# A change to a kernel

A Trainium2 kernel in raw Bass. Each change is traced through the code before it is run; then its result is given, and at the end why.

## The inputs

From the reference program:

~~~python
D_MODEL = 1024
BATCH = 1
SEQ = 1024
DEPTH = 1
DEC_BATCH = 8
DEC_SEQ = 4
PAST_LEN = 1024
PAGE_SIZE = 128
N_HEADS = 8
HEAD_DIM = 64
KV_HEADS = 4
ATT_WIDTH = N_HEADS * HEAD_DIM
IDX_HEADS = 8
IDX_DIM = 64
TOPK_MAX = 256
Q_BLOCK = 128
HG_HEADS = 4
HG_KDIM = 128
HG_VDIM = 128
HG_KWIDTH = HG_HEADS * HG_KDIM
HG_VWIDTH = HG_HEADS * HG_VDIM
HG_CHUNK = 64
D_FF = 2816
ROPE_THETA = 10000.0
NORM_EPS = 1e-6
_SEGMENTS = (ATT_WIDTH, KV_HEADS * HEAD_DIM, KV_HEADS * HEAD_DIM,
             IDX_HEADS * IDX_DIM, IDX_DIM, IDX_HEADS,
             HG_KWIDTH, HG_KWIDTH, HG_VWIDTH, HG_VWIDTH,
             D_MODEL, D_MODEL)
IN_COLS = sum(_SEGMENTS)
kernel_name = 'hybrid_dsa_hgrn2_macaron_step'
F32 = jnp.float32
~~~

The reference program's inputs, by name, type and shape:

~~~text
x_prompt: float32 [1, 1024, 1024]
x_sample: float32 [8, 4, 1024]
cache_k: float32 [1, 80, 128, 4, 64]
cache_v: float32 [1, 80, 128, 4, 64]
cache_idx_k: float32 [1, 80, 128, 64]
state_hgrn: float32 [1, 8, 4, 128, 128]
page_table: int32 [8, 8]
hg_lower_bound: float32 [2, 512]
ffn1_norm: float32 [1, 1024]
ffn1_w_gate: float32 [1, 1024, 2816]
ffn1_w_up: float32 [1, 1024, 2816]
ffn1_w_down: float32 [1, 2816, 1024]
mix_norm: float32 [1, 1024]
w_in: float32 [1, 1024, 5704]
q_norm: float32 [1, 64]
k_norm: float32 [1, 64]
hg_norm: float32 [1, 128]
w_branch_attn: float32 [1, 512, 1024]
w_branch_hgrn: float32 [1, 512, 1024]
w_out: float32 [1, 1024, 1024]
ffn2_norm: float32 [1, 1024]
ffn2_w_gate: float32 [1, 1024, 2816]
ffn2_w_up: float32 [1, 1024, 2816]
ffn2_w_down: float32 [1, 2816, 1024]
~~~

## The kernel

This version passes the check below. Parts that the changes do not touch are left out, as marked.

~~~python
import math
from contextlib import ExitStack
import numpy as np
import concourse.bass as bass
from concourse import mybir
from concourse.bass import DynSlice
F32 = mybir.dt.float32
F32R = mybir.dt.float32r
I32 = mybir.dt.int32
ACT = mybir.ActivationFunctionType
ALU = mybir.AluOpType
AX = mybir.AxisListType
P = 128
D = 1024
KD = D // P
SEQ = 1024
TILES = SEQ // P
TT = TILES + 1
DB, DT = 8, 4
NS = DB * DT
T = SEQ + NS
CH = 352
# ... lines 23 to 35 left out
        self.blocks = ExitStack()
# ... lines 37 to 41 left out
        for sem in self.cleared:
# ... lines 43 to 46 left out
    def sb(self, name, shape, dt=F32, side=None, align=32):
        return self.stack.enter_context(self.nc.sbuf_tensor(f"{self.tag}_{name}", shape, dt, side=side, align_bytes=align))
    def ps(self, name, shape, dt=F32):
        return self.stack.enter_context(self.nc.psum_tensor(f"{self.tag}_{name}", shape, dt))
    def sem(self, name):
        self.sems.append(self.nc.alloc_semaphore(name=f"{self.tag}_{name}"))
        return self.sems[-1]
# ... lines 54 to 56 left out
        for sem in Scope.retired:
# ... lines 58 to 63 left out
def idle_products(nc, out, ident, count):
    for _ in range(count):
        nc.tensor.matmul(out, ident[:, :], ident[:, :], start=True, stop=True)
# ... lines 67 to 70 left out
def feed_forward(nc, tag, xT, hhi, hlo, gain, w_gate, w_up, w_down, ident, ones, x_in=None, gain_row=None, next_gain=None,
                 y_out=None, constants=None, x_out=None):
# ... lines 73 to 133 left out
        def bank(i, j):
            return j % 3 if next_gain is not None and isinstance(i, int) and i == LAST else j % 4
# ... lines 136 to 139 left out
            def load(i, u, wait=True):
                if wait:
                    sp.wait_ge(w_lo_done, 6 * i + u - RAW + 1)
                if u < 4:
                    src = (wg, wu)[u % 2][:, :, DynSlice((2 * i + u // 2) * P, P)]
                    dst = raw[:, u % RAW, :].rearrange("p (k f) -> p k f", k=KD)
                else:
                    src = wd[DynSlice(2 * i + u - 4, 1)].rearrange("a p n -> (a p) n")
                    dst = raw[:, u % RAW, :]
                sp.dma_start(dst, src).then_inc(raw_loaded[u % RAW], 16)
# ... lines 150 to 264 left out
            def inverse_root(e):
                w = size(e % NCH)
                act.wait_ge(var_ready, e - E0 + 1)
                if e > E0:
                    act.wait_ge(scaled, 2 * (e - E0))
                nc.scalar.activation(root[:, 0:w], var[:, 0:w], ACT.Ln).then_inc(logged, 1)
                act.wait_ge(logged, e - E0 + 1)
                nc.scalar.activation(root[:, 0:w], root[:, 0:w], ACT.Exp, scale=-0.5).then_inc(rooted, 1)
# ... lines 273 to 725 left out
HD = 64
HEADS, KV = 8, 4
# ... lines 728 to 767 left out
        turned = s.ps("turned", [P, 2, 4, P])
# ... lines 769 to 797 left out
            def load(c):
                if c >= 2:
                    sp.wait_ge(w_lo_done, c - 1)
                w, at = width(c), CHUNKS[c][1]
                sp.dma_start(raw[:, c % 2, :, 0:w], wv[:, :, at:at + w]).then_inc(w_loaded[c % 2], 16)
# ... lines 803 to 861 left out
            def turn(m):
                if m < 0 or m >= M or not turns(m):
                    return
                x = count(turns, m)
                if x >= 2:
                    pe.wait_ge(kept_done, x - 1)
                pe.wait_ge(out_done, m + 1)
                for b in range(1 if kind(m) == "ki" else 2):
                    last = nc.tensor.transpose(turned[:, x % 2, b, :], out[:, m % 4, b * P:(b + 1) * P], ident[:, :])
                last.then_inc(turn_done, 1)
# ... lines 872 to 995 left out
SLABS = TILES - 2 + 1
# ... lines 997 to 1000 left out
SW = PAST + DT
# ... lines 1002 to 1028 left out
        part = relus[:, 2, :]
        big = s.ps("big", [P, 6 * 512])
        turned = s.ps("turned", [P, 2, 512])
        q_in = s.sem("q_in")
# ... lines 1033 to 1038 left out
        zeroed, spread_done = s.sem("zeroed"), s.sem("spread_done")
# ... lines 1040 to 1042 left out
        head_scored, relu_done, head_added, masked = (s.sem("head_scored"), s.sem("relu_done"), s.sem("head_added"),
                                                      s.sem("masked"))
# ... lines 1045 to 1253 left out
        def sections(engine, body, peel_last=False):
# ... lines 1255 to 1382 left out
def attention(nc, mixed_d, masks, pages, first_pages_in, table, qT_d, kT_d, v_prompt, v_sample, cache_k, cache_v, causal, own,
# ... lines 1384 to 1386 left out
    with Scope(nc, "att") as s:
# ... lines 1388 to 1411 left out
        bias = s.sb("bias", [P, 2])
        mass = s.sb("mass", [P, 2, HEADS])
        share = s.sb("share", [P, HEADS])
        heads = s.sb("heads", [P, HEADS * HD])
        big = s.ps("big", [P, 6 * 512])
        turned = s.ps("turned", [P, 2, 512])
# ... lines 1418 to 1420 left out
        zeroed, spread_done = s.sem("zeroed"), s.sem("spread_done")
# ... lines 1422 to 1426 left out
        scored, masked, top_done, bias_done, exp_done = (s.sem("scored"), s.sem("masked"), s.sem("top_done"),
                                                         s.sem("bias_done"), s.sem("exp_done"))
# ... lines 1429 to 1433 left out
        new_stored = s.sem("new_stored")
        q_in = s.sem("q_in")
# ... lines 1436 to 1438 left out
        SCALE = HD ** -0.5
# ... lines 1440 to 1484 left out
            def load_q(t):
                if t:
                    sp.wait_ge(lo_done, t + 2)
                for half in range(2):
                    sp.dma_start(q_raw[half * HD:(half + 1) * HD, :, :],
                                 qT_d[:, :, t * P:(t + 1) * P].rearrange("b (e p) t -> p (b e) t", e=2)).then_inc(q_in, 16)
            def store(t):
                sp.wait_ge(out_kept, t + 1)
                sp.dma_start(mixed_d[0:4, :, t * P:(t + 1) * P].rearrange("b p t -> p b t"), tile_out[:, t % 2, :, :]
                             ).then_inc(stored[t % 2], 16)
# ... lines 1495 to 1652 left out
        def _(act):
# ... lines 1654 to 1670 left out
            for a in range(len(steps) + 5):
                if a < len(steps):
# ... lines 1673 to 1681 left out
                    nc.scalar.activation(probs[:, a % 3, 0:n], logits[:, a % 2, 0:n], ACT.Exp, bias=bias[:, a % 2:a % 2 + 1],
                                         scale=SCALE, accum_out=mass[:, t % 2, h:h + 1]).then_inc(exp_done, 1)
# ... lines 1684 to 1704 left out
        def _(dve):
# ... lines 1706 to 1740 left out
            for a in range(len(steps) + 5):
                if a >= 11 and (a - 3) % HEADS == 0:
# ... lines 1743 to 1750 left out
                    half = HEADS * HD // 2
# ... lines 1752 to 1770 left out
                if 2 <= a <= len(steps) + 1:
# ... lines 1772 to 1776 left out
                    nc.vector.tensor_copy(probsT[:, a % 2, 0:n, :],
                                          turned[:, 0, 0:n * P].rearrange("p (a b) -> p a b", b=P)).then_inc(low_ready, 1)
HG = 4
LEVELS = [64, 32, 16, 8, 4, 2, 1]
NL = len(LEVELS) + 1
LATE = NL - 2
# ... lines 1783 to 1788 stand in the diff
        eG = s.sb("eG", [P, T])
        q_in = s.sb("q_in", [P, T])
        kd = s.sb("kd", [P, T])
        kk = s.sb("kk", [P, T])
        tiny = s.sb("tiny", [P, 1])
        logf = s.sb("logf", [P, T])
# ... lines 1795 to 1805 stand in the diff
        new_st = s.sb("new_st", [P, DB, P])
        oT = s.sb("oT", [P, T])
        rec = s.sb("rec", [P, T])
        sq = s.sb("sq", [P, UW])
        var = s.sb("var", [P, UW])
# ... lines 1811 to 1817 stand in the diff
        omlb = s.sb("omlb", [P, HG])
        lmax = s.sb("lmax", [P, HG])
# ... lines 1820 to 1829 stand in the diff
            return [s.sem(f"{name}{u}") for u in range(2)]
        f_loaded, k_loaded, q_loaded, hv_loaded, gate_loaded = (two("f_loaded"), two("k_loaded"), two("q_loaded"),
                                                                two("hv_loaded"), two("gate_loaded"))
        st_loaded, bound_in, reset_in, masks_in, gain_in, own_in = (s.sem("st_loaded"), s.sem("bound_in"), s.sem("reset_in"),
                                                                     s.sem("masks_in"), s.sem("gain_in"), s.sem("own_in"))
        bound_step, bound_exp, bound_ready = s.sem("bound_step"), s.sem("bound_exp"), s.sem("bound_ready")
        f_ready, log_ready, G_ready, eG_ready = s.sem("f_ready"), s.sem("log_ready"), s.sem("G_ready"), s.sem("eG_ready")
# ... lines 1837 to 1843 stand in the diff
        own_ready, new_done, new_scaled, new_ready, new_stored = (s.sem("own_ready"), s.sem("new_done"), s.sem("new_scaled"),
                                                                  s.sem("new_ready"), s.sem("new_stored"))
        S_stored, rec_stored = s.sem("S_stored"), two("rec_stored")
        squared, summed, var_ready, logged, rooted, multiplied, factor_ready, root_ready, normed, rec_ready = (
            s.sem("squared"), s.sem("summed"), s.sem("var_ready"), s.sem("logged"), s.sem("rooted"), s.sem("multiplied"),
            s.sem("factor_ready"), s.sem("root_ready"), s.sem("normed"), s.sem("rec_ready"))
        block = s.block()
        UNITS = 2 * HG
        CHUNKS_OF = (range(0, TILES // 2), range(TILES // 2, TT))
        COLS = (slice(0, SEQ // 2), slice(SEQ // 2, T))
        WIDTH = (SEQ // 2, T - SEQ // 2)
        def wait(engine, sem, value):
            if not isinstance(value, int) or value > 0:
                engine.wait_ge(sem, value)
# ... lines 1858 to 1884 stand in the diff
            b = LEVELS[n - 1]
            return x.rearrange("p (n b) -> p n b", b=2 * b)[:, :, late * b:late * b + b]
        def span(n, u):
            lo = COLS[u].start
            return slice(lo, COLS[u].stop if LEVELS[n - 1] <= 2 else lo + SEQ // 2)
        def within(n, u):
            return slice(0, (span(n, u).stop - span(n, u).start) // 2)
        def side_by_side(n, u):
            lo = COLS[u].start // 2
            return slice(lo, lo + within(n, u).stop)
        def blocks(x, n):
            return x.rearrange("p (n b) -> p n b", b=LEVELS[n - 1])
# ... lines 1897 to 1904 stand in the diff
            def feat(b, h, u, dst, sem):
                sp.dma_start(dst[:, COLS[u]], feat_d[DynSlice(b + h, 1)][:, :, COLS[u]].rearrange("a p t -> (a p) t")
                             ).then_inc(sem[u], 16)
# ... lines 1908 to 1917 stand in the diff
                             hv_d[lo * P:lo * P + SEQ // 2, DynSlice(P * h, P)].rearrange("(n p) v -> p n v", p=P)
                             ).then_inc(hv_loaded[u], 16)
                if u == 1:
                    sp.dma_start(hv[0:NS, TILES, :], hv_d[SEQ:T, DynSlice(P * h, P)]).then_inc(hv_loaded[u], 16)
            def load_gate(h, u):
                wait(sp, rec_ready, 2 * h + u - 1)
                feat(4, h, u, gate, gate_loaded)
# ... lines 1925 to 1964 stand in the diff
            sp.wait_ge(S_stored, 16 * HG)
            sp.wait_ge(new_stored, 16 * HG)
        @block.gpsimd
        def _(pool):
# ... lines 1969 to 1979 left out
            def gated(h, u):
                V = 2 * h + u
# ... lines 1982 to 1995 stand in the diff
            refine(HG - 1, 1)
            gated(HG - 1, 1)
        @block.scalar
        def _(act):
# ... lines 2000 to 2003 left out
            def logs(h, u):
                U = 2 * h + u
# ... lines 2006 to 2015 stand in the diff
                wait(act, S_ready, TILES * (h - 1) + TILES // 2 * (u + 1))
                wait(act, q_in_ready, U - 1)
                if u == 1:
                    wait(act, new_scaled, h)
                nc.scalar.activation(eG[:, COLS[u]], G[:, COLS[u]], ACT.Exp).then_inc(eG_ready, 1)
            def decays(h, u, passes):
                U = 2 * h + u
                lo = COLS[u].start
                for n in passes:
                    act.wait_ge(dist_ready, LATE * U + max(n, 1))
                    if n == 0:
                        wait(act, kd_turned, chunks_through(h - 1, u))
                        if u == 1:
                            e = kd[:, SEQ:T]
                            nc.scalar.activation(e, e, ACT.Exp)
                        for c in range(TILES // 2):
                            end = lo + (c + 1) * P
# ... lines 2033 to 2039 stand in the diff
                            e = nc.scalar.activation(decay[:, 0, at:at + HD], G[:, x + HD:x + P], ACT.Exp,
                                                     bias=middle[:, u, c:c + 1])
                    else:
                        k = half(kL[:, n - 1, span(n, u)], n, 0)
# ... lines 2044 to 2046 left out
                    e.then_inc(decay_ready, 1)
            def square(h, u):
                V, w = 2 * h + u, WIDTH[u]
                act.wait_ge(o_kept, chunks_through(h, u))
                wait(act, root_ready, V)
                nc.scalar.activation(sq[:, 0:w], oT[:, COLS[u]], ACT.Square, scale=float(P) ** -0.5).then_inc(squared, 1)
            def inverse_root(h, u):
                V, w = 2 * h + u, WIDTH[u]
                act.wait_ge(var_ready, V + 1)
                wait(act, normed, V)
                nc.scalar.activation(root[:, 0:w], var[:, 0:w], ACT.Ln).then_inc(logged, 1)
                act.wait_ge(logged, V + 1)
                nc.scalar.activation(root[:, 0:w], root[:, 0:w], ACT.Exp, scale=-0.5).then_inc(rooted, 1)
            def keep_kd(h, n):
                w = P if n < TILES else NS
                act.wait_ge(kd_turned, TT * h + n + 1)
                if n >= 2:
                    act.wait_ge(st_done, TILES * h + n - 1)
                else:
                    wait(act, st_done, TILES * h)
                    wait(act, new_done, h)
                nc.scalar.activation(kdT[0:w, n % 2, :], kd_ps[0:w, 0:P], ACT.Copy).then_inc(kdT_ready, 1)
# ... lines 2069 to 2103 stand in the diff
        def _(dve):
            nc.vector.memset(tiny[:, :], 1.0e-37).then_inc(tiny_set, 1)
# ... lines 2106 to 2111 left out
            nc.vector.tensor_tensor(lsum[:, :], lexp[:, 0, :], lexp[:, 1, :], ALU.add).then_inc(bound_step, 1)
# ... lines 2113 to 2119 left out
            def forget(h, u):
                dve.wait_ge(f_loaded[u], 16 * h + 16)
                nc.vector.tensor_scalar(f[:, COLS[u]], f[:, COLS[u]], omlb[:, DynSlice(h, 1)], lb[:, DynSlice(h, 1)],
                                        ALU.mult, ALU.add).then_inc(f_ready, 1)
            def scan(h, u):
                U = 2 * h + u
                dve.wait_ge(log_ready, U + 1)
                wait(dve, eG_ready, U - 1)
                wait(dve, decay_ready, (LATE + 1) * (U - 1))
                dve.wait_ge(reset_in, 16)
                nc.vector.tensor_tensor_scan(G[:, COLS[u]], reset[:, COLS[u]], logf[:, COLS[u]], 0.0, ALU.mult, ALU.add
                                             ).then_inc(G_ready, 1)
                dve.wait_ge(G_ready, U + 1)
            def distances(h, u, passes):
                U = 2 * h + u
                lo = COLS[u].start
                for n in passes:
                    if n == 0:
# ... lines 2138 to 2140 left out
                        dve.wait_ge(kk_ready, U + 1)
                        if u:
                            wait(dve, kd_turned, chunks_through(h - 1, u))
                            ends = G[:, SEQ:T].rearrange("p (n b) -> p n b", b=DT)[:, :, DT - 1:DT]
                            nc.vector.tensor_tensor(kd[:, SEQ:T].rearrange("p (n b) -> p n b", b=DT),
                                                    kk[:, SEQ:T].rearrange("p (n b) -> p n b", b=DT),
                                                    ends.broadcast_to([P, DB, DT]), ALU.add)
                        starts = G[:, lo:lo + SEQ // 2].rearrange("p (c t) -> p c t", t=P)[:, :, HD - 1]
                        last = nc.vector.tensor_scalar(middle[:, u, :], starts, -1.0, None, ALU.mult)
                    else:
                        b = LEVELS[n - 1]
# ... lines 2152 to 2158 stand in the diff
            def carried_queries(h, u):
                U = 2 * h + u
                dve.wait_ge(eG_ready, U + 1)
                dve.wait_ge(q_loaded[u], 16 * h + 16)
                wait(dve, o_done, chunks_through(h - 1, u))
                nc.vector.tensor_tensor(q_in[:, COLS[u]], q[:, COLS[u]], eG[:, COLS[u]], ALU.mult
                                        ).then_inc(q_in_ready, 1)
            def queries(h, u, passes):
# ... lines 2167 to 2214 stand in the diff
                ends = eG[:, SEQ:T].rearrange("p (b j) -> p b j", j=DT)[:, :, DT - 1:DT]
                nc.vector.tensor_tensor(new_st[:, :, :], st[:, :, :], ends.broadcast_to([P, DB, P]), ALU.mult
                                        ).then_inc(new_scaled, 1)
            def new_states(h):
                dve.wait_ge(new_scaled, h + 1)
                dve.wait_ge(new_done, h + 1)
                for x in range(2):
                    st_x = new_st[:, 4 * x:4 * x + 4, :]
                    new = nc.vector.tensor_tensor(st_x, st_x, sum_ps[:, x, :].rearrange("p (a b) -> p a b", b=P), ALU.add)
                new.then_inc(new_ready, 1)
            def variance(h, u):
# ... lines 2226 to 2232 left out
                nc.vector.tensor_scalar(v, total, 1.0 / P, EPS, ALU.mult, ALU.add).then_inc(var_ready, 1)
            def factor(h, u):
                V, w = 2 * h + u, WIDTH[u]
                dve.wait_ge(multiplied, 2 * V + 2)
                nc.vector.tensor_scalar(tmp[:, 0:w], tmp[:, 0:w], -0.5, 1.5, ALU.mult, ALU.add).then_inc(factor_ready, 1)
            def norm(h, u):
                V, w = 2 * h + u, WIDTH[u]
                dve.wait_ge(root_ready, V + 1)
                wait(dve, rec_stored[u], 16 * h)
# ... lines 2242 to 2278 stand in the diff
            norm(HG - 1, 1)
        @block.tensor
        def _(pe):
# ... lines 2282 to 2303 stand in the diff
                    pe.wait_ge(own_ready, h + 1)
                    for x in range(2):
                        last = nc.tensor.matmul(sum_ps[:, x, :], kdT[0:NS, n % 2, :],
                                                own_v[:, 4 * x:4 * x + 4, :].rearrange("p a b -> p (a b)"),
                                                start=True, stop=True)
# ... lines 2309 to 2321 stand in the diff
                        last = nc.tensor.matmul(o[:, DT * b:DT * (b + 1)], st[:, b, :],
                                                q_in[:, SEQ + DT * b:SEQ + DT * (b + 1)], start=False, stop=(b == DB - 1))
                last.then_inc(o_done, 1)
            def sums(h, u):
# ... lines 2326 to 2363 stand in the diff
    wr = w_hgrn.rearrange("(k p) n -> p k n", p=P)
    halves = raw[:, u, :].rearrange("p (m k f) -> p m k f", m=2, k=4)
# ... lines 2366 to 2369 left out
    engine.dma_start(halves[:, 1, :, :], wr[:, :, DynSlice(n * P, P)]).then_inc(w_loaded[u], 16)
def merge(nc, xT, x_in, mixed_d, feat_d, w_attn, w_hgrn, w_out, raw, w_loaded, ident):
    RING = 3
    with Scope(nc, "merge") as s:
# ... lines 2374 to 2381 left out
        both = s.sb("both", [P, 2, CH])
        ps = s.ps("ps", [P, 2, 2, 512])
# ... lines 2384 to 2397 left out
        def pairs(engine, body):
# ... lines 2399 to 2446 left out
        def _(act):
            def hi(u):
# ... lines 2449 to 2579 left out
        ident = s.sb("ident", [P, P])
        ones = s.sb("ones", [P, P])
        table = s.sb("table", [1, DB * PAGES], I32)
        w_loaded, x_in = [s.sem(f"w_loaded{u}") for u in range(2)], s.sem("x_in")
# ... lines 2584 to 2589 left out
                xT = x1.sb("xT", [P, KD, T], align=512)
# ... lines 2591 to 2605 left out
                masks = mix.sb("masks", [P, SLABS, SW], mybir.dt.bfloat16)
# ... lines 2607 to 2613 left out
            xT = rear.sb("xT", [P, KD, T], align=512)
# ... lines 2615 to 2637 left out
    half = HD // 2
# ... lines 2639 to 2652 left out
    levels = np.concatenate([((s_ // (2 * b) == t_ // (2 * b)) & (s_ % (2 * b) < b))[:, row[row % (2 * b) >= b]] for b in LEVELS]
                            + [s_ == t_], 1)
# ... lines 2655 to 2683 left out
~~~

## The check

Each version is built for the chip and then run in the instruction-level simulator with its race detector on. The run must end, and the outputs must be finite and agree with the reference within bounds. A version can fail by a data race, a semaphore race, a deadlock, NaN or inf, wrong values, a read of memory that it has not written, or a refusal by the build. The simulator fills memory that was never written with NaN and refuses most reads of bytes that still belong to an earlier tile. The race detector takes semaphore waits and drains, with what follows from them, as order. Queue order serves between TensorE's matmuls and transposes, except in the row-tile case below; on another engine it does not order a compute instruction's write after an earlier compute instruction's read, whatever the distance. It also counts as data races, when nothing orders them, two engines on one PSUM bank and 32-partition quadrant, reads included; two matmuls from different row tiles of one tiling mode into one bank and quadrant; and two Pool instructions in which different Q7 cores both read or both write the same 16 partitions, the cores being counted from each operand's start partition. A wait on an engine's compute instruction covers its earlier compute instructions. Most reads of SBUF or PSUM bytes last written under another tensor's name are refused, padding included.

## Change 1, to the kernel above

~~~diff
--- before.py
+++ after.py
@@ -1783,6 +1783,8 @@
 UW = SEQ // 2 + NS
 def recurrence(nc, mixed_d, feat_d, hv_d, state_in, state_prompt, state_sample, bound, hg_gain, resets, level_masks, owner,
                ident, ones, xT, x_d, x_in, w_raw, load_first):
+    RING = 4
+    HALF_AT = (0, 4 * HD)
     with Scope(nc, "hg") as s:
         f = s.sb("f", [P, T])
         G = s.sb("G", [P, T])
@@ -1795,11 +1797,12 @@
         decay = s.sb("decay", [P, LATE, UW // 2])
         q = s.sb("q", [P, T])
         qL = s.sb("qL", [P, NL - 1, T // 2])
+        k_in = s.sb("k_in", [P, T])
         kL = s.sb("kL", [P, LATE + 1, T])
         hv = s.sb("hv", [P, TT, P])
         st = s.sb("st", [P, DB, P])
         gate = s.sb("gate", [P, T])
-        attn = s.sb("attn", [P, 3, P])
+        attn = s.sb("attn", [P, 3, HALF_AT[1] + (NL - 5) * HD + P])
         kdT = s.sb("kdT", [P, 2, P])
         S = s.sb("S", [P, 2, P])
         own_v = s.sb("own_v", [NS, DB, P])
@@ -1811,7 +1814,7 @@
         root = s.sb("root", [P, UW])
         middle = s.sb("middle", [P, 2, TILES // 2])
         reset = s.sb("reset", [P, T])
-        masks = s.sb("masks", [P, (NL - 1) * HD + P], I32)
+        masks = s.sb("masks", [P, (NL - 1) * HD + P])
         own = s.sb("own", [NS, DB])
         lb_in = s.sb("lb_in", [P, 2, HG])
         lb = s.sb("lb", [P, HG])
@@ -1820,10 +1823,10 @@
         lexp = s.sb("lexp", [P, 2, HG])
         lsum = s.sb("lsum", [P, HG])
         gain = s.sb("gain", [P, 2])
-        pairs = s.ps("pairs", [P, 3, 512])
-        o_ps = s.ps("o_ps", [P, 512])
-        kd_ps = s.ps("kd_ps", [P, 512])
-        st_ps = s.ps("st_ps", [P, 512])
+        pairs = s.ps("pairs", [P, RING, 512])
+        o_ps = s.ps("o_ps", [P, 2, 256])
+        turned = s.ps("turned", [P, 512])
+        kd_ps, st_ps, unread = turned[:, 0:P], turned[:, P:2 * P], turned[:, 2 * P:3 * P]
         sum_ps = s.ps("sum_ps", [P, 2, 512])
         tmp = sq
         def two(name):
@@ -1837,7 +1840,7 @@
         k_ready, q_in_ready, gain_ready = s.sem("k_ready"), s.sem("q_in_ready"), s.sem("gain_ready")
         dist_ready, decay_ready, qL_ready = s.sem("dist_ready"), s.sem("decay_ready"), s.sem("qL_ready")
         tiny_set, kk_logged, kk_ready = s.sem("tiny_set"), s.sem("kk_logged"), s.sem("kk_ready")
-        pairs_done, placed = s.sem("pairs_done"), s.sem("placed")
+        pairs_done, masked = s.sem("pairs_done"), s.sem("masked")
         zeroed = s.sem("zeroed")
         kd_turned, kdT_ready, o_done, o_kept = s.sem("kd_turned"), s.sem("kdT_ready"), s.sem("o_done"), s.sem("o_kept")
         st_done, S_ready = s.sem("st_done"), s.sem("S_ready")
@@ -1858,27 +1861,28 @@
         HALVES = 2 * TILES + 1
         def halves_through(h, n):
             return HALVES * h + min(2 * n + 2, HALVES)
-        def placed_through(h, i):
-            h, i = (h, i) if i >= 0 else (h - 1, HALVES + i)
-            return (4 * HALVES - 1) * h + min(4 * i + 4, 4 * HALVES - 1)
-        def bank(h, i):
-            return (HALVES * h + i) % 3
+        def masked_through(h, i):
+            return HALVES * h + i + 1
         def halves_of(n):
             return ((2 * n, 0), (2 * n + 1, 1)) if n < TILES else ((2 * n, 1),)
         def chunks_through(h, u):
             return TT * h + CHUNKS_OF[u][-1] + 1
         def heads(engine, unit):
             def both(h, first=False, last=False):
-                unit(h, 0, (h, 1), None if first else (h - 1, 1))
-                unit(h, 1, None if last else (h + 1, 0), (h, 0))
+                unit(h, 0, (h, 1), None if first else (h - 1, 1), None if last else (h + 1, 0))
+                unit(h, 1, None if last else (h + 1, 0), (h, 0), None if last else (h + 1, 1))
             both(0, first=True)
             with engine.Fori(1, HG - 1) as h:
                 both(h)
             both(HG - 1, last=True)
         def heads_one_by_one(unit):
             for h in range(HG):
-                unit(h, 0, (h, 1), (h - 1, 1) if h else None)
-                unit(h, 1, (h + 1, 0) if h + 1 < HG else None, (h, 0))
+                later = h + 1 < HG
+                unit(h, 0, (h, 1), (h - 1, 1) if h else None, (h + 1, 0) if later else None)
+                unit(h, 1, (h + 1, 0) if later else None, (h, 0), (h + 1, 1) if later else None)
+        def following(h, u, after):
+            ends = [(after[0], CHUNKS_OF[after[1]][0])] if after else [None]
+            return list(zip(CHUNKS_OF[u], [(h, n) for n in CHUNKS_OF[u][1:]] + ends))
         def tile(n):
             return slice(n * P, (n + 1) * P) if n < TILES else slice(SEQ, T)
         def half(x, n, late):
@@ -1897,8 +1901,7 @@
         def products_of(n, x):
             w = P if n < TILES else NS
             levels = range(1, 5) if x == 0 else range(5 if n < TILES else NL - 2, NL)
-            out = [(y, i * w // 2, w // 2) for i, y in enumerate(levels)]
-            return out + [(NL, len(out) * w // 2, w)] * x
+            return [(y, (y - 1) * HD - HALF_AT[x], w // 2) for y in levels] + [(NL, (NL - 1) * HD - HALF_AT[1], w)] * x
         @block.sync
         def _(sp):
             sp.dma_start(lb_in[:, :, :], bound).then_inc(bound_in, 16)
@@ -1908,10 +1911,14 @@
             def load_f(h, u):
                 wait(sp, qL_ready, (NL - 1) * (2 * h + u - 1))
                 feat(8, h, u, f, f_loaded)
-            def load(h, u):
+            def load_k(h, u):
+                wait(sp, kk_logged, 2 * h + u - 1)
+                wait(sp, k_ready, 2 * h + u - 1)
+                feat(12, h, u, k_in, k_loaded)
+            def load_q(h, u):
                 wait(sp, pairs_done, halves_through(h - 1, CHUNKS_OF[u][-1]))
-                feat(12, h, u, kL[:, LATE, :], k_loaded)
                 feat(0, h, u, q, q_loaded)
+            def load_hv(h, u):
                 wait(sp, o_done, chunks_through(h - 1, u))
                 lo = u * TILES // 2
                 sp.dma_start(hv[:, lo:lo + TILES // 2, :],
@@ -1925,40 +1932,49 @@
             def load_state(h):
                 wait(sp, o_done, TT * h)
                 sp.dma_start(st[:, :, :], state_in[DynSlice(h, 1)].rearrange("a k b v -> (a k) b v")).then_inc(st_loaded, 16)
-            def store(h, u, waited=False):
-                if not waited:
-                    sp.wait_ge(rec_ready, 2 * h + u + 1)
+            def store(h, u):
+                sp.wait_ge(rec_ready, 2 * h + u + 1)
                 sp.dma_start(mixed_d[DynSlice(h + 4, 1)][:, :, COLS[u]].rearrange("a p t -> (a p) t"), rec[:, COLS[u]]
                              ).then_inc(rec_stored[u], 16)
+            def store_new(h):
+                sp.wait_ge(new_ready, h + 1)
+                sp.dma_start(state_sample[DynSlice(h, 1)].rearrange("a k b v -> (a k) b v"), new_st[:, :, :]
+                             ).then_inc(new_stored, 16)
             load_f(0, 0)
+            load_k(0, 0)
             sp.dma_start(reset[:, :], resets).then_inc(reset_in, 16)
-            load(0, 0)
+            load_q(0, 0)
             load_f(0, 1)
-            sp.dma_start(masks[:, :], level_masks.bitcast(I32)).then_inc(masks_in, 16)
+            load_hv(0, 0)
+            load_k(0, 1)
+            sp.dma_start(masks[:, :], level_masks).then_inc(masks_in, 16)
             sp.dma_start(gain[:, 0:1], hg_gain).then_inc(gain_in, 16)
             sp.dma_start(own[:, :], owner).then_inc(own_in, 16)
-            load_state(0)
+            load_q(0, 1)
             load_gate(0, 0)
-            sp.dma_start(xT[:, :, :], x_d).then_inc(x_in, 16)
-            def unit(h, u, after, before):
+            def unit(h, u, after, before, beyond):
+                if u == 0 and before:
+                    store_new(h - 1)
+                if u == 0:
+                    load_state(h)
                 if after:
-                    load(*after)
-                if after:
-                    load_gate(*after)
-                if before:
-                    store(*before, waited=after is not None)
-                if not isinstance(h, int) or h + 1 < HG:
-                    load_f(h + 1, u)
+                    load_hv(*after)
+                if u == 0 and not before:
+                    sp.dma_start(xT[:, :, :], x_d).then_inc(x_in, 16)
+                if beyond:
+                    load_f(*beyond)
+                    load_k(*beyond)
+                    load_q(*beyond)
                 if u == 1:
                     sp.wait_ge(S_ready, TILES * h + TILES)
                     sp.dma_start(state_prompt[DynSlice(h, 1)].rearrange("a k v -> (a k) v"), S[:, 1, :]
                                  ).then_inc(S_stored, 16)
-                    sp.wait_ge(new_ready, h + 1)
-                    sp.dma_start(state_sample[DynSlice(h, 1)].rearrange("a k b v -> (a k) b v"), new_st[:, :, :]
-                                 ).then_inc(new_stored, 16)
-                    if after:
-                        load_state(h + 1)
-            heads(sp, unit)
+                if before:
+                    store(*before)
+                if after:
+                    load_gate(*after)
+            heads_one_by_one(unit)
+            store_new(HG - 1)
             store(HG - 1, 1)
             for u in range(2):
                 sp.wait_ge(rec_stored[u], 16 * HG)
@@ -1982,14 +1998,14 @@
                 pool.wait_ge(normed, V + 1)
                 pool.wait_ge(gate_loaded[u], 16 * h + 16)
                 nc.gpsimd.tensor_tensor(rec[:, COLS[u]], rec[:, COLS[u]], gate[:, COLS[u]], ALU.mult).then_inc(rec_ready, 1)
-            def unit(h, u, after, before):
+            def unit(h, u, after, before, beyond):
                 if before:
                     newton(*before)
                     refine(*before)
                     gated(*before)
             for n in range(1, LATE + 1):
-                nc.gpsimd.memset(half(kL[:, n - 1, 0:span(n, 1).stop], n, 1), 0.0)
-            nc.gpsimd.memset(attn[:, :, :], 0.0).then_inc(zeroed, 1)
+                last = nc.gpsimd.memset(half(kL[:, n - 1, 0:span(n, 1).stop], n, 1), 0.0)
+            last.then_inc(zeroed, 1)
             load_first(pool)
             heads(pool, unit)
             newton(HG - 1, 1)
@@ -2006,10 +2022,12 @@
                 act.wait_ge(f_ready, U + 1)
                 nc.scalar.activation(logf[:, COLS[u]], f[:, COLS[u]], ACT.Ln).then_inc(log_ready, 1)
                 act.wait_ge(k_loaded[u], 16 * h + 16)
-                nc.scalar.activation(kL[:, LATE, COLS[u]], kL[:, LATE, COLS[u]], ACT.Copy,
-                                     scale=omlb[:, DynSlice(h, 1)]).then_inc(k_ready, 1)
-                act.wait_ge(k_ready, U + 1)
-                nc.scalar.activation(kk[:, COLS[u]], kL[:, LATE, COLS[u]], ACT.Ln, bias=tiny[:, 0:1]).then_inc(kk_logged, 1)
+                nc.scalar.activation(kk[:, COLS[u]], k_in[:, COLS[u]], ACT.Ln, scale=omlb[:, DynSlice(h, 1)],
+                                     bias=tiny[:, 0:1]).then_inc(kk_logged, 1)
+            def scaled_keys(h, u):
+                wait(act, pairs_done, halves_through(h - 1, CHUNKS_OF[u][-1]))
+                nc.scalar.activation(kL[:, LATE, COLS[u]], k_in[:, COLS[u]], ACT.Copy, scale=omlb[:, DynSlice(h, 1)]
+                                     ).then_inc(k_ready, 1)
             def total_decay(h, u):
                 U = 2 * h + u
                 act.wait_ge(G_ready, U + 1)
@@ -2033,7 +2051,7 @@
                             e = nc.scalar.activation(kd[:, end - P:end], kk[:, end - P:end], ACT.Exp, bias=G[:, end - 1:end])
                     elif n == 1:
                         wait(act, pairs_done, halves_through(h - 1, CHUNKS_OF[u][-1]))
-                        wait(act, qL_ready, (NL - 1) * (U - 1) + 1)
+                        wait(act, qL_ready, (NL - 1) * U)
                         for c in range(TILES // 2):
                             at, x = c * HD, lo + c * P
                             nc.scalar.activation(kL[:, 0, x:x + HD], kk[:, x:x + HD], ACT.Exp, bias=G[:, x + HD - 1:x + HD])
@@ -2069,35 +2087,41 @@
             def keep_o(h, n):
                 w = P if n < TILES else NS
                 act.wait_ge(o_done, TT * h + n + 1)
-                nc.scalar.activation(oT[:, tile(n)], o_ps[:, 0:w], ACT.Copy).then_inc(o_kept, 1)
-            def unit(h, u, after, before):
-                keep_kd(h, CHUNKS_OF[u][0])
+                nc.scalar.activation(oT[:, tile(n)], o_ps[:, n % 2, 0:w], ACT.Copy).then_inc(o_kept, 1)
+            def unit(h, u, after, before, beyond):
                 if before:
                     square(*before)
-                for j, n in enumerate(CHUNKS_OF[u]):
+                for j, (n, nxt) in enumerate(following(h, u, after)):
+                    if nxt:
+                        keep_kd(*nxt)
                     if after and j == 0:
-                        logs(*after)
+                        total_decay(*after)
+                        scaled_keys(*after)
                     if after and j == 1:
-                        decays(*after, (0,))
-                        total_decay(*after)
-                    if before and j == 1:
-                        inverse_root(*before)
+                        decays(*after, (3, 4))
                     if after and j == 2:
-                        decays(*after, range(3, LATE + 1))
+                        decays(*after, (1,))
+                    if beyond and n == CHUNKS_OF[u][-1]:
+                        logs(*beyond)
                     if j == 0:
                         wait(act, normed, 2 * h + u - 1)
                     keep_o(h, n)
-                    if n != CHUNKS_OF[u][-1]:
-                        keep_kd(h, n + 1)
+                    if after and j == 0:
+                        decays(*after, (0, 2))
+                    if before and j == 1:
+                        inverse_root(*before)
                     if after and j == 1:
-                        decays(*after, (1, 2))
+                        decays(*after, (5, 6))
             act.wait_ge(bound_ready, 2)
             act.wait_ge(tiny_set, 1)
             logs(0, 0)
+            scaled_keys(0, 0)
             decays(0, 0, (0,))
             total_decay(0, 0)
-            decays(0, 0, range(1, LATE + 1))
-            heads(act, unit)
+            decays(0, 0, (*range(2, LATE + 1), 1))
+            keep_kd(0, 0)
+            logs(0, 1)
+            heads_one_by_one(unit)
             square(HG - 1, 1)
             inverse_root(HG - 1, 1)
         @block.vector
@@ -2152,7 +2176,7 @@
                         x = span(n, u)
                         at = G[:, x].rearrange("p (n b) -> p n b", b=2 * b)[:, :, b - 1:b]
                         at = at.broadcast_to([P, (x.stop - x.start) // (2 * b), b])
-                        wait(dve, qL_ready, (NL - 1) * (U - 1) + n)
+                        wait(dve, qL_ready, (NL - 1) * U)
                         nc.vector.tensor_tensor(blocks(decay[:, n - 1, within(n, u)], n), half(G[:, x], n, 1), at, ALU.subtract)
                         last = nc.vector.tensor_tensor(half(kL[:, n - 1, x], n, 0), half(kk[:, x], n, 0), at, ALU.add)
                     last.then_inc(dist_ready, 1)
@@ -2167,48 +2191,53 @@
                 U = 2 * h + u
                 for n in passes:
                     if n <= LATE:
-                        dve.wait_ge(decay_ready, (LATE + 1) * U + n + 1)
+                        dve.wait_ge(decay_ready, (LATE + 1) * U + (n if n > 1 else LATE + 1))
                         d = blocks(decay[:, n - 1, within(n, u)], n)
                     else:
                         dve.wait_ge(f_ready, U + 1)
                         d = half(f[:, span(n, u)], n, 1)
                     nc.vector.tensor_tensor(blocks(qL[:, n - 1, side_by_side(n, u)], n), half(q[:, span(n, u)], n, 1), d, ALU.mult
                                             ).then_inc(qL_ready, 1)
-            def chunk(h, n):
+            def mask(h, n):
                 w = P if n < TILES else NS
-                at = attn[0:w, n % 2 if n < TILES else 2, 0:w]
                 for i, x in halves_of(n):
                     dve.wait_ge(pairs_done, HALVES * h + i + 1)
-                    if x == 0 or n == TILES:
-                        wait(dve, o_done, TT * h + max(n - 1, 0))
-                    if h == 0 and n == 0 and x == 0:
+                    if x == 0:
+                        wait(dve, o_done, TT * h + n - (2 if n < 2 else 1))
+                    elif n == TILES:
+                        wait(dve, o_done, TT * h)
+                    if h == 0 and i == 0:
                         dve.wait_ge(masks_in, 16)
-                        dve.wait_ge(zeroed, 1)
-                    for j, (y, lo, c) in enumerate(products_of(n, x)):
-                        product, mask = pairs[0:w, bank(h, i), lo:lo + c], masks[0:w, (y - 1) * HD:(y - 1) * HD + c]
-                        wait(dve, placed, placed_through(h, i - 1) + j)
-                        if y < NL:
-                            place = nc.vector.copy_predicated(half(at, y, 1), blocks(mask, y), blocks(product, y))
-                        else:
-                            place = nc.vector.copy_predicated(at, mask, product)
-                        place.then_inc(placed, 1)
-                if n < TILES:
-                    dve.wait_ge(st_done, TILES * h + n + 1)
-                    wait(dve, S_ready, TILES * h + n)
-                    wait(dve, o_done, TT * h + n)
-                    if n == 1:
-                        wait(dve, S_stored, 16 * h)
-                    if n:
-                        nc.vector.scalar_tensor_tensor(S[:, n % 2, :], S[:, (n + 1) % 2, :], eG[:, n * P + P - 1:n * P + P],
-                                                       st_ps[:, 0:P], ALU.mult, ALU.add).then_inc(S_ready, 1)
+                    to, product = attn[0:w, n % 2 if n < TILES else 2, HALF_AT[x]:], pairs[0:w, i % RING, :]
+                    kept = masks[0:w, HALF_AT[x]:]
+                    if n < TILES:
+                        c = (4 if x == 0 else NL - 3) * HD
+                        last = nc.vector.tensor_tensor(to[:, 0:c], product[:, 0:c], kept[:, 0:c], ALU.mult)
                     else:
-                        nc.vector.tensor_copy(S[:, 0, :], st_ps[:, 0:P]).then_inc(S_ready, 1)
+                        lo, hi = (products_of(n, x)[y][1] for y in (0, 2))
+                        def levels(t):
+                            return t[:, lo:hi].rearrange("p (y c) -> p y c", c=HD)[:, :, 0:NS // 2]
+                        nc.vector.tensor_tensor(levels(to), levels(product), levels(kept), ALU.mult)
+                        last = nc.vector.tensor_tensor(to[:, hi:hi + NS], product[:, hi:hi + NS], kept[:, hi:hi + NS], ALU.mult)
+                    last.then_inc(masked, 1)
+            def state(h, n):
+                dve.wait_ge(st_done, TILES * h + n + 1)
+                wait(dve, S_ready, TILES * h + n)
+                wait(dve, o_done, TT * h + n - (1 if n == 0 else 0))
+                if n == 1:
+                    wait(dve, S_stored, 16 * h)
+                if n:
+                    nc.vector.scalar_tensor_tensor(S[:, n % 2, :], S[:, (n + 1) % 2, :], eG[:, n * P + P - 1:n * P + P],
+                                                   st_ps, ALU.mult, ALU.add).then_inc(S_ready, 1)
+                else:
+                    nc.vector.tensor_copy(S[:, 0, :], st_ps).then_inc(S_ready, 1)
             def own_values(h):
                 dve.wait_ge(hv_loaded[1], 32 * h + 32)
                 dve.wait_ge(own_in, 16)
                 wait(dve, new_done, h)
                 nc.vector.tensor_tensor(own_v[:, :, :], hv[0:NS, TILES:TT, :].broadcast_to([NS, DB, P]),
                                         own[:, :].unsqueeze(2).broadcast_to([NS, DB, P]), ALU.mult).then_inc(own_ready, 1)
+            def decayed_states(h):
                 dve.wait_ge(st_loaded, 16 * h + 16)
                 wait(dve, new_stored, 16 * h)
                 wait(dve, new_ready, h)
@@ -2242,37 +2271,53 @@
                 dve.wait_ge(gain_ready, 1)
                 nc.vector.scalar_tensor_tensor(rec[:, COLS[u]], oT[:, COLS[u]], gain[:, 1:2], root[:, 0:w], ALU.mult,
                                                ALU.mult).then_inc(normed, 1)
-            def unit(h, u, after, before):
-                for j, n in enumerate(CHUNKS_OF[u]):
+            def unit(h, u, after, before, beyond):
+                for j, (n, nxt) in enumerate(following(h, u, after)):
+                    if n < TILES:
+                        state(h, n)
+                    else:
+                        new_states(h)
                     if after and j == 0:
-                        forget(*after)
-                    if u == 1 and j == 0:
-                        own_values(h)
-                    if after and j == 1:
-                        scan(*after)
                         distances(*after, (0, 2))
                     if before and j == 1:
                         variance(*before)
+                    if after and j == 1:
+                        distances(*after, (5, 6))
+                    if u == 1 and j == 2:
+                        own_values(h)
                     if after and j == 2:
-                        distances(*after, range(3, LATE + 1))
+                        queries(*after, (4, 5, 6))
+                    if u == 1 and j == 3:
+                        decayed_states(h)
+                    if u == 0 and j == 3 and beyond:
+                        forget(*beyond)
+                    if nxt:
+                        mask(*nxt)
+                    if after and j == 0:
+                        distances(*after, (3, 4))
+                    if after and j == 1:
                         carried_queries(*after)
-                        queries(*after, (1, 2))
+                        queries(*after, (2, 3))
                     if before and j == 2:
                         factor(*before)
-                    if after and j == 3:
-                        queries(*after, range(3, NL))
+                    if after and j == 2:
+                        queries(*after, (7, 1))
+                    if u == 1 and j == 3 and beyond:
+                        forget(*beyond)
+                    if beyond and n == CHUNKS_OF[u][-1]:
+                        scan(*beyond)
                     if before and j == 3:
                         norm(*before)
-                    chunk(h, n)
-                if u == 1:
-                    new_states(h)
             forget(0, 0)
             scan(0, 0)
             distances(0, 0, (0, *range(2, LATE + 1)))
             carried_queries(0, 0)
-            queries(0, 0, range(1, NL))
+            queries(0, 0, (*range(2, LATE + 1), LATE + 1, 1))
+            forget(0, 1)
+            mask(0, 0)
             dve.wait_ge(gain_in, 16)
             nc.vector.tensor_scalar(gain[:, 1:2], gain[:, 0:1], float(P) ** -0.5, None, ALU.mult).then_inc(gain_ready, 1)
+            scan(0, 1)
             heads_one_by_one(unit)
             variance(HG - 1, 1)
             factor(HG - 1, 1)
@@ -2282,22 +2327,24 @@
             def pair_products(h, n):
                 w = P if n < TILES else NS
                 for i, x in halves_of(n):
-                    if h or i >= 3:
-                        pe.wait_ge(placed, placed_through(h, i - 3))
+                    if i < RING:
+                        wait(pe, masked, masked_through(h - 1, HALVES - 1))
+                    else:
+                        pe.wait_ge(masked, masked_through(h, i - RING))
                     for y, lo, c in products_of(n, x):
                         moving = qL[:, y - 1, n * HD:n * HD + c] if y < NL else q[:, tile(n)]
-                        last = nc.tensor.matmul(pairs[0:w, bank(h, i), lo:lo + c], kL[:, min(y - 1, LATE), tile(n)], moving,
+                        last = nc.tensor.matmul(pairs[0:w, i % RING, lo:lo + c], kL[:, min(y - 1, LATE), tile(n)], moving,
                                                 start=True, stop=True)
                     last.then_inc(pairs_done, 1)
             def turn(h, n):
                 w = P if n < TILES else NS
                 wait(pe, kdT_ready, TT * h + n)
-                nc.tensor.transpose(kd_ps[0:w, 0:P], kd[:, tile(n)], ident[:, :]).then_inc(kd_turned, 1)
+                nc.tensor.transpose(kd_ps[0:w, :], kd[:, tile(n)], ident[:, :]).then_inc(kd_turned, 1)
             def states(h, n):
                 pe.wait_ge(kdT_ready, TT * h + n + 1)
                 if n < TILES:
                     wait(pe, S_ready, TILES * h + n)
-                    nc.tensor.matmul(st_ps[:, 0:P], kdT[:, n % 2, :], hv[:, n, :], start=True, stop=True
+                    nc.tensor.matmul(st_ps, kdT[:, n % 2, :], hv[:, n, :], start=True, stop=True
                                      ).then_inc(st_done, 1)
                 else:
                     pe.wait_ge(var_ready, 2 * h + 1)
@@ -2309,13 +2356,21 @@
                     last.then_inc(new_done, 1)
             def outputs(h, n):
                 w = P if n < TILES else NS
-                pe.wait_ge(placed, placed_through(h, 2 * n + 1))
-                wait(pe, o_kept, TT * h + n)
-                o = o_ps
-                last = nc.tensor.matmul(o[:, 0:w], hv[0:w, n, :], attn[0:w, n % 2 if n < TILES else 2, 0:w], start=True, stop=(n == 0))
-                if 0 < n < TILES:
+                o, kept = o_ps[:, n % 2, 0:w], attn[0:w, n % 2 if n < TILES else 2, :]
+                wait(pe, o_kept, TT * h + n - (1 if n > 1 else 0))
+                carried = 0 < n < TILES
+                if carried:
                     pe.wait_ge(S_ready, TILES * h + n)
-                    last = nc.tensor.matmul(o[:, 0:w], S[:, (n + 1) % 2, :], q_in[:, tile(n)], start=False, stop=True)
+                    nc.tensor.matmul(o, S[:, (n + 1) % 2, :], q_in[:, tile(n)], start=True, stop=False)
+                order = halves_of(n) if carried else halves_of(n)[::-1]
+                for i, x in order:
+                    pe.wait_ge(masked, masked_through(h, i))
+                    for y, lo, c in products_of(n, x)[::1 if carried else -1]:
+                        part = kept[:, HALF_AT[x] + lo:HALF_AT[x] + lo + c]
+                        if y == NL:
+                            last = nc.tensor.matmul(o, hv[0:w, n, :], part, start=not carried, stop=carried)
+                        else:
+                            last = nc.tensor.matmul(half(o, y, 1), hv[0:w, n, :], blocks(part, y), start=False, stop=(n == 0 and y == 1))
                 if n == TILES:
                     pe.wait_ge(st_loaded, 16 * h + 16)
                     for b in range(DB):
@@ -2326,38 +2381,38 @@
                 V, w = 2 * h + u, WIDTH[u]
                 pe.wait_ge(squared, V + 1)
                 wait(pe, var_ready, V)
-                wait(pe, new_ready, h + u)
+                if u == 1:
+                    pe.wait_ge(new_ready, h + 1)
                 for x in range(u + 1):
                     c = w // (u + 1)
                     last = nc.tensor.matmul(sum_ps[:, x, 0:c], ones[:, :], sq[:, x * c:(x + 1) * c], start=True, stop=True)
                 last.then_inc(summed, 1)
-            def unit_ready(h, u):
+            def ready(h, u):
                 U = 2 * h + u
+                pe.wait_ge(zeroed, 1)
                 pe.wait_ge(qL_ready, (NL - 1) * (U + 1))
                 pe.wait_ge(decay_ready, (LATE + 1) * (U + 1))
+                pe.wait_ge(k_ready, U + 1)
                 pe.wait_ge(q_in_ready, U + 1)
                 pe.wait_ge(hv_loaded[u], 16 * (u + 1) * (h + 1))
-            idle_products(nc, kd_ps[:, P:2 * P], ident, 60)
-            pe.wait_ge(zeroed, 1)
-            unit_ready(0, 0)
+            def unit(h, u, after, before, beyond):
+                for n, nxt in following(h, u, after):
+                    if nxt:
+                        if n == CHUNKS_OF[u][-1]:
+                            ready(*after)
+                        turn(*nxt)
+                        pair_products(*nxt)
+                    outputs(h, n)
+                    if nxt:
+                        states(*nxt)
+                    if before and n == CHUNKS_OF[u][0]:
+                        sums(*before)
+            idle_products(nc, unread, ident, 60)
+            ready(0, 0)
+            turn(0, 0)
             pair_products(0, 0)
-            turn(0, 0)
             states(0, 0)
-            chunks = [(h, n) for h in range(HG) for n in range(TT)]
-            for (h, n), then in zip(chunks, chunks[1:] + [None]):
-                if then:
-                    if then[1] in (CHUNKS_OF[0][0], CHUNKS_OF[1][0]):
-                        unit_ready(then[0], int(then[1] > 0))
-                    pair_products(*then)
-                    idle_products(nc, kd_ps[:, P:2 * P], ident, 6)
-                outputs(h, n)
-                if then:
-                    turn(*then)
-                    states(*then)
-                if n == CHUNKS_OF[0][0] and h:
-                    sums(h - 1, 1)
-                if n == CHUNKS_OF[1][0]:
-                    sums(h, 0)
+            heads(pe, unit)
             sums(HG - 1, 1)
 def load_branch_weights(engine, w_attn, w_hgrn, raw, w_loaded, n, u):
     wa = w_attn.rearrange("(G g r d) n -> g d G r n", G=2, g=2, r=2)
~~~

### Trace

1. Hunks in diff order.
- Constants: `RING = 4` and `HALF_AT = (0, 256)` are new.
- SBUF: `k_in` is new (4224 B a partition), `attn` goes from 3x128 to 3x576 words, and `masks` becomes float32.
- PSUM: `pairs` has 4 banks, `o_ps` is `[P, 2, 256]`, `kd_ps`, `st_ps` and `unread` are slices of one `turned [P, 512]`, and `sum_ps` stays at 2 banks.
- Semaphores: `placed` becomes `masked`.
- Helpers: `masked_through`, the fifth argument `beyond`, `following`, and new offsets in `products_of`.
- Sync: loads are split into `load_k`, `load_q` and `load_hv`; `store_new` is new; the order changes.
- Pool: `attn` is no longer zeroed.
- ACT: `logs` reads `k_in`, `scaled_keys` is new, `keep_o` picks an `o_ps` half, and the decays are reordered.
- DVE: `chunk` splits into `mask` and `state`, `decayed_states` splits off, and distances and queries are reordered.
- PE: the pair ring is 4, `outputs` sums masked parts per level, `sums` and `ready` change, and the loop order is new.

2. PSUM total. `pairs` is 4x512x4 = 8 KiB, which is 4 banks. `o_ps` is 2x256x4 = 2048 B, one bank. `turned` is 512x4 = 2048 B, one bank. `sum_ps` is two. The sum is 8 banks, the whole memory, and by these sizes every tensor fills whole banks. It fits. Both `o_ps` halves lie in one bank, and `kd_ps` and `st_ps` lie in another.

3. Offsets. With NL = 8, levels 1 to 4 sit at 0, 64, 128 and 192; levels 5 to 7 at 0, 64 and 128 of the second half; the diagonal at 192, width 128, ending at 320. 256 + 320 = 576 equals both the `attn` and `masks` widths. In bounds.

4. Is unwritten `attn` read now that its zeroing is gone? `mask` writes columns 0:256 and 0:320 for full tiles. For tile 8, it writes y = 6 and 7, 16 columns each at 64 and 128, plus 32 at 192, and `outputs` reads exactly those. `wait(masked, masked_through(h, i))` stands before each read. No unwritten byte is read.

5. Output accumulation. For n = 0 and n = 8 the reversed order starts with the diagonal, `start=not carried`, over the full width. For carried tiles the `S` product starts over the full width. The level parts then add into `half(o, y, 1)`. The Trainium skill's page on PSUM says that a first matmul clears the bits of the whole bank; the previous group in the other half is complete in PE order by then, so no sum is lost.

6. Does the start-up deadlock? DVE runs forget, scan, distances, queries, `forget(0, 1)`, `mask(0, 0)`. PE `ready(0, 0)` needs zeroed 1, qL 7, decay 7, k_ready 1, q_in_ready 1 and `hv_loaded[0]` 16, all produced without needing PE. ACT `keep_kd(0, 0)` needs kd_turned 1, which PE issues first. `logs(0, 1)` needs f_ready 2, from `forget(0, 1)`, issued before `mask(0, 0)`. `scan(0, 1)` then gets log_ready 2. Progress continues.

7. Decay order for U = 1. ACT issues passes 0, 2, then 3, 4, then 5, 6, then 1. `queries` waits 7U + n for n from 2 to 6, and 7U + 7 for n = 1. Pass 2 is the second increment, 3 the third, up to 6 the sixth, and 1 the seventh. The counts match. DVE's `dist_ready` order 0, 2, 3, 4, 5, 6 matches `LATE * U + max(n, 1)` too.

8. The bank `turned`. Who writes and reads it? Apart from PE's start-up idle products, which write 256:384 through `unread`, PE `turn` writes columns 0:128, ACT `keep_kd` reads them, PE `states` writes 128:256, and DVE `state` reads them through `st_ps`. Question: is DVE's `state(0, 0)` ordered against PE's next `turn(0, 1)`? PE's order is `turn(0, 0)`, `pair_products(0, 0)`, `states(0, 0)`, then in `unit(0, 0)`, trip n = 0, `turn(0, 1)`. The only wait in `turn` is `wait(pe, kdT_ready, TT * h + n)` = 1, already met because `states(0, 0)` waited for kdT_ready >= 1. Meanwhile `state(0, 0)` starts on `st_done >= 1`; its `o_done` term is -1 and skipped, and its `S_ready` term is 0 and skipped. Its `tensor_copy(S[:, 0, :], st_ps)` reads the bank on 128 partitions.

9. Could another PE wait cover that copy? PE first waits on `S_ready` 1 in `outputs(0, 1)`, a trip later. Between `states(0, 0)` and `turn(0, 1)` nothing refers to DVE's `state(0, 0)`: `ready(*after)` is called only for n == 3 in unit 0. So a PE write and a DVE read of one bank and all four quadrants have no order. The skill's PSUM page says disjoint columns of one bank still collide and that guarding goes by bank and quadrant, not by address. Followed to a failure.

10. The same pair in the middle: `states(0, 2)` ends trip 1, then trip 2 begins with `turn(0, 3)`, waiting kdT_ready 3, already met; `state(0, 2)` on DVE waits st_done 3. Unordered again. ACT's `keep_kd(0, 1)`, after kd_turned 2, also reads the bank beside `state(0, 0)` with no shared wait.

11. The bank `o_ps`. `outputs(0, 2)` waits `o_kept >= 0 + 2 - 1 = 1`, so only `keep_o(0, 0)` is done. `keep_o(0, 1)` may still be reading the other half. Other PE waits there: kdT_ready 3 comes from `keep_kd(0, 2)`, which ACT issues before `keep_o(0, 1)`; S_ready 2 and masked 5 and 6 come from DVE work that precedes any wait on decays issued after `keep_o(0, 1)`. A second unordered pair, ACT read against PE write.

12. Remaining places. `pairs` uses `i % RING` with `masked_through(h, i - RING)`, and the first four halves wait for the previous head's last one; four separate banks, so closed. `kL[:, LATE]` is rewritten by `scaled_keys` after `pairs_done` of the same half of the previous head: closed. `k_in` reloads wait on `kk_logged` and `k_ready`, both ACT readers: closed. SBUF grows by about 9.4 KiB; the total cannot be formed from the printed lines.

13. Weighing. No build refusal or deadlock shows in the lines. The `turned` bank conflict is met first, in the very first trip of the first head, and follows from missing order, not from timing; `o_ps` comes two trips later. The forecast is a data race by PSUM bank conflict.

Verdict before the run: it fails with a data race (chance of passing: 4 in 100).

### Result

The version failed with a data race.

~~~text
PsumBankConflict: PSUM bank conflict (core 0): DVE READ(hg_turned) and the earlier PE WRITE(hg_turned) both use PSUM bank 5, partitions 0-31, and nothing orders them: the earlier instruction is PE instruction #10852 and engine DVE is only synchronized with PE instructions through #10851.
Prior Instruction I-16788 :  PE Matmult wait:S[hg_kdT_ready]>=1 out=[dt.float32@hg_turned_set:[[512, 128], [1, 128]]] in=[dt.float32@core_ident_set:[[128, 128], [1, 128]], dt.float32@hg_kd_set+128:[[1056, 128], [1, 128]]] start_tensor_calc=True stop_tensor_calc=True is_transpose=True tile_size=(128, 128) tile_position=(0, 0)  update:S[hg_kd_turned]++1
Current Instruction I-15984 : DVE TensorCopy wait:S[hg_st_done]>=1 out=[dt.float32@hg_S_set:[[256, 128], [1, 128]]] in=[dt.float32@hg_turned_set+128:[[512, 128], [1, 128]]]  update:S[hg_S_ready]++1
~~~

## Trying a fix

Steps 8 and 9 found it: PE instruction #10852 is `turn(0, 1)`, while the DVE copy, knowing PE only through #10851, is `state(0, 0)`, both on `hg_turned`, bank 5. `turn` needs a wait for the preceding state; step 11's `o_ps` pair needs the full `o_kept` count.

~~~diff
--- before.py
+++ after.py
@@ -2340,4 +2340,5 @@
                 w = P if n < TILES else NS
                 wait(pe, kdT_ready, TT * h + n)
+                wait(pe, S_ready, TILES * h + n)
                 nc.tensor.transpose(kd_ps[0:w, :], kd[:, tile(n)], ident[:, :]).then_inc(kd_turned, 1)
             def states(h, n):
@@ -2358,5 +2359,5 @@
                 w = P if n < TILES else NS
                 o, kept = o_ps[:, n % 2, 0:w], attn[0:w, n % 2 if n < TILES else 2, :]
-                wait(pe, o_kept, TT * h + n - (1 if n > 1 else 0))
+                wait(pe, o_kept, TT * h + n)
                 carried = 0 < n < TILES
                 if carried:
~~~

`turn(h, n)` now follows `state(h, n - 1)`, and `keep_kd(h, n)` inherits that order through `kd_turned`; `outputs(h, n)` follows `keep_o(h, n - 1)`. Both shared banks become serial. The risk is a deadlock, but `states(h, n)` already waits for the same `S_ready` count for full tiles later in that trip, and `state(h, n - 1)` needs only earlier outputs. PSUM stays at eight banks. A fault in left-out lines could still show. Chance of passing: 77 in 100.

The patched version passed the check.

The run confirms that the patched version has no unordered pair left that the check reports; it was not run on a chip. Neither line was tried alone. Both add real order, and the overlaps that they forbid are the faults themselves: `turn` beside the last state read, and `outputs` beside the other half's `keep_o`. The wait in `turn` also holds back `pair_products(h, n)` and the `outputs` call of that trip, which come after it in the PE queue and do not touch `turned`. The forecast's "needs only earlier outputs" is false: `state` also waits for `st_done`, `S_ready` and, at `n == 1`, `S_stored`.

## Why change 1 failed

The rule in the check's description and on the Trainium skill's PSUM page is that two engines need an order on one bank and quadrant, whatever the columns. Before the change, `kd_ps` and `st_ps` had a bank each, and `o_ps` waited for the full `o_kept` count. On a chip, overlap in time would go wrong: the page measures `PSUM_COLLISION` and mostly wrong data read. Not run there.

The trace in hindsight. Step 8 decided it. Step 9 is false where it says "PE first waits on `S_ready` 1 in `outputs(0, 1)`, a trip later": `states(0, 1)`, in the same trip, already waits for `S_ready` 1 through `wait(pe, S_ready, TILES * h + n)`. That wait still follows `turn(0, 1)`, so the finding stands.

Step 11's second fault follows from the code but was not run to a message. The patched version keeps the two halves of `o_ps` and waits for the full `o_kept` count, which orders that pair. Step 10's ACT read beside the DVE read is likewise unreported; the new wait in `turn` orders it through `kd_turned`. Step 12 rightly left the SBUF total open, because some allocations stand in left-out lines.

To carry over. When a change packs PSUM tensors that had a bank each into slices or halves of one bank, list every engine that reads or writes any slice, and check that every two accesses by different engines to one bank and 32-partition quadrant are ordered, whatever their columns and two reads included. The order may follow from other waits.
